# A change to a kernel

A Trainium2 kernel in raw Bass. Each change is traced through the code before it is run; then its result is given, and at the end why.

## The inputs

From the reference program:

~~~python
D_MODEL = 1024
BATCH = 1
SEQ = 1024
DEPTH = 1
N_META = 16
GRID_W = 64
HEAD_DIM = 64
N_Q_HEADS = 8
N_KV_HEADS = 2
GQA_GROUP = N_Q_HEADS // N_KV_HEADS
ATTN_WIDTH = N_Q_HEADS * HEAD_DIM
KV_WIDTH = N_KV_HEADS * HEAD_DIM
FOURIER_GROUPS = 8
FOURIER_GROUP_DIM = 64
FOURIER_WIDTH = FOURIER_GROUPS * FOURIER_GROUP_DIM
MIX_WIDTH = FOURIER_WIDTH + ATTN_WIDTH
IN_WIDTH = 2 * FOURIER_WIDTH + ATTN_WIDTH + 2 * KV_WIDTH + ATTN_WIDTH
SPLIT_POINTS = (FOURIER_WIDTH, 2 * FOURIER_WIDTH, 2 * FOURIER_WIDTH + ATTN_WIDTH,
                2 * FOURIER_WIDTH + ATTN_WIDTH + KV_WIDTH,
                2 * FOURIER_WIDTH + ATTN_WIDTH + 2 * KV_WIDTH)
Q_BLOCK = 128
ROPE_THETA = 10000.0
AXIS_ROT_DIM = HEAD_DIM // 2
AXIS_N_FREQ = AXIS_ROT_DIM // 2
EPS = 1e-6
PLE_DIM = 256
D_MIX = D_MODEL
RET_HEADS = 4
RET_HEAD_DIM = 128
RET_WIDTH = RET_HEADS * RET_HEAD_DIM
RET_CHUNK = 128
MLA_HEADS = 8
MLA_NOPE_DIM = 64
MLA_ROPE_DIM = 32
MLA_V_DIM = 64
MLA_Q_LORA = 384
def setup_inputs(seed=0):
    out = dict(first_inputs(seed))
    for name, value in second_inputs(seed + 1).items():
        if name != "x":
            out[name + "_2"] = value
    return out
def setup_inputs(seed=0):
    import zlib
    import numpy as np
    out = dict(_drawn_inputs(seed))
    spreads = {}
    factors = {'b_fmix': 3.725,
     'q_norm_g': 8.0,
     'k_norm_g': 8.0,
     'mla_q_norm_2': 7.703,
     'mla_kv_norm_2': 5.123,
     'ple_norm_2': 3.581,
     'b_ple_gate_2': 8.0,
     'ret_gn_w_2': 8.0}
    for name, (base, spread) in spreads.items():
        noise = np.random.default_rng([zlib.crc32(name.encode()), seed]).standard_normal(out[name].shape)
        drawn = base * np.exp(spread * noise) if base else spread * noise
        out[name] = __import__('jax').numpy.asarray(drawn.astype(out[name].dtype))
    for name, factor in factors.items():
        out[name] = (out[name] * factor).astype(out[name].dtype)
    return out
~~~

## The kernel

This version passes the check below. Parts that the changes do not touch are left out, as marked.

~~~python
from contextlib import ExitStack
import numpy as np
import concourse.bass as bass
from concourse import mybir
F32 = mybir.dt.float32
F32R = mybir.dt.float32r
BF16 = mybir.dt.bfloat16
I32 = mybir.dt.int32
ALU = mybir.AluOpType
ACT = mybir.ActivationFunctionType
AX = mybir.AxisListType
P = 128
T = 1024
META = 16
L = T + META
# ... lines 16 to 20 left out
NL = L // 2
# ... lines 22 to 29 left out
HALF = 512
# ... lines 31 to 33 left out
    at = len(LOADS)
# ... lines 35 to 60 left out
        self.sem, self.step, self.value, self.at, self.counted = sem, step, 0, {}, False
    def up(self, *names):
        self.value += self.step
        for n in names:
            assert not self.counted or self.at[n] == self.value, n
            self.at[n] = self.value
        return self.sem, self.step
    def on(self, name):
        return self.sem, self.at[name] if self.counted else self.at.get(name, self.step)
# ... lines 70 to 72 left out
    def then_inc(self, sem, by):
        return self
    def wait_ge(self, sem, value):
        return self
# ... lines 77 to 80 left out
def two_block_kernel(nc, xT, pT, pos, slabs, cols, squares, rope1, dft, wf, cd, outT):
    with ExitStack() as ctx:
        base = 16512
        top = 207 * 1024
        def at(name, shape, dt, kb):
            size = int(np.prod(shape[1:])) * (2 if dt == BF16 else 4)
            assert int(kb * 1024) + size <= top, (name, kb, size)
            return nc.alloc_sbuf_tensor_at(name, shape, dt, offset=base + int(kb * 1024))
# ... lines 89 to 98 left out
        TINY = at("tiny", [P, 64], F32, 26.5)
# ... lines 100 to 103 left out
        XH = at("xh", [P, KT, L], F32R, 27)
        XL = at("xl", [P, KT, L], F32R, 59.5)
        X = at("x", [P, KT, L], F32, 92)
        FT = at("ft", [P, 4, 1042], F32, 92)
        K1 = at("k1", [P, L], F32, 112.75)
        V1 = at("v1", [P, L + META], F32, 117)
        Q1 = at("q1", [P, 4, T], F32, 121.25)
        TMP = [at(f"tmp{j}", [P, L], F32, 137.5 + 4.125 * j) for j in range(5)]
        COS1 = at("cos1", [P, L], F32, 158.25)
        SIN1 = at("sin1", [P, L], F32, 162.5)
        GT = at("gt", [P, KT, T], F32, 166.75)
        RS = at("rs", [P, L], F32, 199)
        RBM = at("rbm", [P, P], F32, 204)
        GTH = [at(f"gth{j}", [P, T], F32, (199, 162.5)[j]) for j in range(2)]
        CT = at("ct", [P, MT5, NL], F32, 92)
        ST = at("st", [P, MT5, NL], F32, 102.25)
        FE = at("fe", [P, 4, NM + 1], F32, 137.5)
        FO = at("fo", [P, 4, NM + 1], F32, 146)
        WF = at("wf", [64, 512], F32, 108.5)
        CD = at("cd", [64, 2, P], F32, 110.5)
        WBD = at("wbd", [P, 2, 4, P], F32, 158)
        GA = at("ga", [P, MT5, 512], F32, 27)
        GB = at("gb", [P, MT5, 512], F32, 37)
        QSB = at("qsb", [P, NL], F32, 203.5)
        PSB = at("psb", [P, NL], F32, 162.5)
        PTH = [at(f"pth{j}", [P, 8, HALF], F32R, (27, 68.25)[j]) for j in range(2)]
        PTL = [at(f"ptl{j}", [P, 8, HALF], F32R, (43, 84.25)[j]) for j in range(2)]
        PM = [at(f"pm{j}", [P, 4, META], F32, 205.75 + 0.25 * j) for j in range(2)]
# ... lines 132 to 137 stand in the diff
        QST = [at(f"qst{j}", [P, T], F32R, (199, 101.25)[j]) for j in range(2)]
        PB = [at(f"pb{j}", [P, T], F32, (154.75, 158.75, 112.75, 116.75)[j]) for j in range(4)]
        SMC = at("smc", [P, 2, 4 * META], F32, 203)
        OT = [at(f"ot{j}", [P, HALF], F32, 162.75 + 2 * j) for j in range(2)]
        MH = at("mh", [P, KT, T], F32R, 27)
        ML = at("ml", [P, KT, T], F32R, 59)
        H = at("h", [P, KT, T], F32, 92)
        COS2 = at("cos2", [P, T], F32, 124)
        SIN2 = at("sin2", [P, T], F32, 128)
        COS3 = at("cos3", [P, T], F32, 132)
        SIN3 = at("sin3", [P, T], F32, 136)
        PI = at("pi", [P, T], I32, 140)
        ANG = at("ang", [P, T], F32, 144)
        KR_ = at("kround", [P, T], F32, 148)
        RED = at("red", [P, T], F32, 152)
        N1 = [at(f"n1{j}", [P, T], F32, 199 + 4 * j) for j in range(2)]
        ACC1 = at("acc1", [P, T], F32, 156)
        ACC2 = at("acc2", [P, T], F32, 164)
        RS1 = at("rs1", [P, T], F32, 160)
        MX = at("mx", [P, KT, T], F32, 140)
        GR = at("gr", [P, 4, T], F32, 156)
        RRAW = at("rraw", [P, T], F32, 172)
# ... lines 160 to 226 left out
        PS = [ctx.enter_context(nc.psum_tensor(f"ps{n}", [P, 2, HALF], F32)) for n in "abcd"]
        A, B, C, Dp = range(4)
        MUL, ADD, SUB, MAX = ALU.mult, ALU.add, ALU.subtract, ALU.max
        psum = signal("psum_written")
        acted = signal("act_written")
        vec = signal("dve_written")
        pooled = signal("pool_written")
# ... lines 234 to 256 left out
        def pieces(p, m):
            (a, _, _), (b, _, _), (c, _, _) = thirds(p, m)
            return [(0, 352, a), (352, 352, b), (704, T - 704, c[:, 0:T - 704]), (T, META, c[:, T - 704:L - 704])]
# ... lines 260 to 264 left out
        def project(e, s, blocks, xh, xl, outs, name, hi=None, lo=None, m=P, used=True, between=None, total=None, n=0):
# ... lines 266 to 268 left out
            for blk, kt in blocks:
# ... lines 270 to 272 left out
                for pas, (lw, xx) in enumerate(((wh, xh), (wh, xl), (wl, xh))):
# ... lines 274 to 277 left out
                    for o, c0, cn in outs:
                        t = e.matmul(o, lhsT=lw, rhs=xx(kt, c0, cn), start=n == 0, stop=n == total - 1,
                                     skip_group_check=True)
# ... lines 281 to 283 left out
        def split(e, s):
# ... lines 285 to 288 left out
            e.tensor_tensor(WH[j][:, :], RAW[:, j, :], ONE[:, 0:1].to_broadcast([P, 1024]), MUL
# ... lines 290 to 306 left out
        def token_sums(e, pair, tile, rhs, w, name, meta=False, bank=0, first=True, last=True):
            n = 9 if meta else 8
            for c in range(n):
                rows = P if c < 8 else META
                t = e.matmul(PS[pair][0:rows, bank, c * w:c * w + w], lhsT=tile[:, c * P:c * P + rows], rhs=rhs,
                             start=first and c == 0, stop=last, skip_group_check=True)
            t.then_inc(*psum.up(name))
        def token_root(e, pair, n, w, name, meta=False, off=0, bank=0):
            o = 18 * off
            t = e.activation(TOK[:, o:o + 8 * w], PS[pair][:, bank, 0:8 * w], ACT.Sqrt, scale=1.0 / n, bias=col("eps"))
            if meta:
                m = slice(o + 8 * w, o + 9 * w)
                t = e.activation(TOK[0:META, m], PS[pair][0:META, 0, 8 * w:9 * w], ACT.Sqrt, scale=1.0 / n,
                                 bias=col("eps", 0, 0, META))
            t.then_inc(*acted.up(name))
        def token_reciprocal(e, w, name, meta=False, off=0):
            o = 18 * off
            t = e.reciprocal(TOK[:, o:o + 8 * w], TOK[:, o:o + 8 * w])
            if meta:
                m = slice(o + 8 * w, o + 9 * w)
                t = e.reciprocal(TOK[0:META, m], TOK[0:META, m])
            t.then_inc(*vec.up(name))
        def repeat(e, src, w, rb, name, meta=False):
            t = e.activation(rb.rearrange("p (c n) -> p c n", n=P // w),
                             src[:, 0:8 * w].unsqueeze(2).to_broadcast([P, 8 * w, P // w]), ACT.Copy)
            if meta:
                t = e.activation(RBM[0:META, :].rearrange("p (c n) -> p c n", n=P // w),
                                 src[0:META, 8 * w:9 * w].unsqueeze(2).to_broadcast([META, w, P // w]), ACT.Copy)
            t.then_inc(*acted.up(name))
        def spread(e, pair, rb, name, meta=None):
            for c in range(8):
                t = e.transpose(PS[pair][:, c // 4, (c % 4) * P:(c % 4) * P + P], rb[:, c * P:c * P + P], SQC[:, 0, :])
            if meta is not None:
                t = e.transpose(PS[meta][:, 0, 0:META], RBM[0:META, :], SQC[0:META, 0, 0:META])
            t.then_inc(*psum.up(name))
        def place_all(e, pair, src, name, meta=None):
            for c in range(8):
                t = e.transpose(PS[pair][:, c // 4, (c % 4) * P:(c % 4) * P + P], src[:, c:c + 1].to_broadcast([P, P]),
                                SQC[:, 0, :])
            if meta is not None:
                t = e.transpose(PS[meta][:, 0, 0:META], src[0:META, 8:9].to_broadcast([META, P]),
                                SQC[0:META, 0, 0:META])
# ... lines 349 to 353 left out
        def half_sums(e, pair, tile, h, name, first=True, last=True):
            for c in range(4 * h, 4 * h + 4):
                t = e.matmul(PS[pair][:, h, c:c + 1], lhsT=tile[:, c * P:c * P + P], rhs=SQC[:, 1, 0:1],
                             start=first and c == 4 * h, stop=last, skip_group_check=True)
# ... lines 358 to 363 left out
        def half_spread(e, pair, src, h, name):
            for c in range(4):
                t = e.transpose(PS[pair][:, h, c * P:c * P + P], src[:, 4 * h + c:4 * h + c + 1].to_broadcast([P, P]),
# ... lines 367 to 378 left out
        def act_norm1(e):
# ... lines 380 to 384 left out
            for kt in range(KT):
# ... lines 386 to 388 left out
                e.activation(x_square(kt), X[:, kt, :], ACT.Square).then_inc(*acted.up(("x sq", kt)))
# ... lines 390 to 394 left out
            e.activation(RS[:, T:L], PS[Dp][:, 0, 0:META], ACT.Copy)
# ... lines 396 to 409 left out
        def dve_norm1(e):
# ... lines 411 to 414 left out
            for kt in range(1, KT):
# ... lines 416 to 418 left out
                e.tensor_tensor(TMP[4][:, :], TMP[4][:, :], x_square(kt), ADD).then_inc(*vec.up(("x sum", kt)))
# ... lines 420 to 423 left out
            for m in range(KT + 1):
                if m < KT:
# ... lines 426 to 428 left out
                    e.scalar_tensor_tensor(out=TMP[2 + m % 2][:, :], in0=X[:, m, :], scalar=col("norm_g", m),
# ... lines 430 to 440 left out
        def dve_f_in(e):
            x_ready(e)
            e.memset(FT[:, :, L:L + 2], 0.0).then_inc(*vec.up("ft zero"))
            for j in range(4):
                e.wait_ge(*psum.on(("f_in", j)))
                for c, n, o in pieces(*((A, C), (B, Dp))[j % 2]):
                    c = c + META if c < T else 0
# ... lines 448 to 451 left out
        def pe_f_in(e):
            e.wait_ge(*acted.on("x rs"))
            e.wait_ge(*split_done(S_IN1 + 1))
            for kt in range(KT):
                e.wait_ge(*acted.on(("x high", kt)))
                for pas in range(3):
                    if pas == 1:
                        e.wait_ge(*x_low(kt))
                    for j in range(2):
                        w = (WL if pas == 2 else WH)[j][:, kt * P:kt * P + P]
                        x = (XL if pas == 1 else XH)[:, kt, :]
                        for o, c0, cn in thirds(*((A, C), (B, Dp))[j]):
                            t = e.matmul(o, lhsT=w, rhs=x[:, c0:c0 + cn], start=kt == 0 and pas == 0,
                                         stop=kt == KT - 1 and pas == 2, skip_group_check=True)
# ... lines 466 to 473 left out
        def act_head_in(e, j):
# ... lines 475 to 487 left out
            w = L if j == 0 else T
# ... lines 489 to 507 left out
        def dve_turn(e, j):
            w, g = (L, "k_g") if j == 0 else (T, "q_g")
# ... lines 510 to 524 left out
            e.tensor_tensor(t1[:, 0:w], t1[:, 0:w], t2[:, 0:w], ADD).then_inc(*vec.up(("sum turned", j)))
# ... lines 526 to 528 left out
        def dve_head_out(e, j):
# ... lines 530 to 532 left out
            if j == 0:
                e.tensor_tensor(K1[:, T:L], t1[:, T:L], PS[Dp][:, 0, 0:META], MUL)
# ... lines 535 to 554 left out
        def act_heads(e):
# ... lines 556 to 559 left out
            t = e.activation(V1[:, L:L + META], o, ACT.Copy)
# ... lines 561 to 596 left out
        def dve_gate(e, m):
            e.wait_ge(*acted.on(("gate", m)))
            e.scalar_tensor_tensor(out=GT[:, m, :], in0=GTH[m % 2][:, :], scalar=1.0, in1=both((A, B)[m % 2]),
                                   op0=ADD, op1=MUL).then_inc(*vec.up(("gate", m)))
        def pe_mixes(e):
# ... lines 602 to 604 left out
            for a in range(2):
                t = e.matmul(PS[C][:, a, :], lhsT=CD[:, a, :], rhs=WF[:, :], start=True, stop=True,
                             skip_group_check=True)
# ... lines 608 to 610 left out
            e.wait_ge(*psum.on("mixes"))
            load(e, "ct", CT[:, :, :], dft[0].rearrange("(m p) n -> p m n", p=P))
            load(e, "st", ST[:, :, :], dft[1].rearrange("(m p) n -> p m n", p=P))
        def dve_fold(e):
            e.wait_ge(*vec.on(("heads", 4)))
            e.tensor_tensor(FE[:, :, 0:NM], FT[:, :, 0:NM], FT[:, :, L:L - NM:-1], ADD)
            e.tensor_tensor(FO[:, :, 0:NM], FT[:, :, 0:NM], FT[:, :, L:L - NM:-1], SUB).then_inc(*vec.up("ft folded"))
            e.wait_ge(*vec.on("ft folded"))
            e.memset(WBD[:, :, :, :], 0.0).then_inc(*vec.up("wbd zero"))
            e.wait_ge(*vec.on("wbd zero"))
            e.wait_ge(*psum.on("mixes"))
            for a in range(2):
                for h in range(2):
                    rows = slice(64 * h, 64 * h + 64)
                    t = e.tensor_copy(WBD[rows, a, :, 64 * h:64 * h + 64],
                                      PS[C][rows, a, :].rearrange("p (j two c) -> p j two c", two=2, c=64)[:, :, h, :])
            t.then_inc(*vec.up("wbd"))
        def mixed_pair(mt):
            return (A, B, C, Dp)[mt % 4]
        def four_pair(n):
            return (B, A)[n % 2] if n < 6 else (C, Dp)[n - 6]
        def fourier_free(e, n):
# ... lines 633 to 639 stand in the diff
            e.wait_ge(*vec.on(("gate", 7)))
            e.wait_ge(*vec.on("wbd"))
            for mt in range(MT5):
                w = min(P, NM - mt * P)
                p = mixed_pair(mt)
                if mt >= 4:
                    e.wait_ge(*acted.on(("mixed", mt - 4)))
                for a, F_ in enumerate((FE, FO)):
                    for ct in range(4):
                        t = e.matmul(PS[p][0:w, a, ct * P:ct * P + P], lhsT=F_[:, ct, mt * P:mt * P + w],
                                     rhs=WBD[:, a, ct, :], start=True, stop=True, skip_group_check=True)
                t.then_inc(*psum.up(("mixed", mt)))
            e.wait_ge(*acted.on(("mixed", MT5 - 1)))
            e.wait_ge(*landed["ct"].on("all"))
            e.wait_ge(*landed["st"].on("all"))
            for n in range(8):
                if n == 2:
                    pe_values_in(e)
                if n == 5:
                    e.wait_ge(*acted.on(("k both", 1)))
                    pe_meta_scores(e, 0)
                if n == 7:
# ... lines 662 to 666 left out
                c0, cn = h * (NL // 2), NL // 2
                for a, (G_, TB) in enumerate(((GA, CT), (GB, ST))):
                    for mt in range(MT5):
                        w = min(P, NM - mt * P)
                        t = e.matmul(PS[p][:, a, 0:cn], lhsT=G_[0:w, mt, dt * P:dt * P + P],
                                     rhs=TB[0:w, mt, c0:c0 + cn], start=mt == 0, stop=mt == MT5 - 1,
                                     skip_group_check=True)
                t.then_inc(*psum.up(("four", n)))
        def act_fourier(e):
# ... lines 676 to 681 left out
            for kv in range(2):
# ... lines 683 to 685 left out
                e.activation(KHH[kv][mine, :], K1[mine, :], ACT.Copy).then_inc(*acted.up(("k high", kv)))
                e.activation(KHH[kv][rest, :], K1[mine, :], ACT.Copy).then_inc(*acted.up(("k both", kv)))
            for n in range(7):
                act_four(e, n)
                if n == 1:
                    act_values_in(e)
                if n == 4:
                    act_meta_scores(e, 0)
        def act_four(e, n):
            cn = NL // 2
            e.wait_ge(*psum.on(("four", n)))
            if n >= 1:
                e.wait_ge(*vec.on(("four", n - 1)))
            e.activation(QSB[:, 0:cn], PS[four_pair(n)][:, 1, 0:cn], ACT.Copy).then_inc(*acted.up(("four", n)))
        def dve_fourier(e):
            for kv in range(2):
                mine, rest = slice(64 * kv, 64 * kv + 64), slice(64 - 64 * kv, 128 - 64 * kv)
                e.wait_ge(*acted.on(("k high", kv)))
                e.tensor_tensor(KLL[kv][mine, :], K1[mine, :], KHH[kv][mine, :], SUB)
                e.tensor_tensor(KLL[kv][rest, :], K1[mine, :], KHH[kv][mine, :], SUB).then_inc(*vec.up(("k low", kv)))
            dve_stage_first(e)
            for n in range(7):
                dve_four(e, n)
# ... lines 709 to 715 stand in the diff
            p = PS[four_pair(n)]
            k0 = META - 1 if h == 0 else 0
            k1 = cn if h == 0 else cn - 1
            e.wait_ge(*acted.on(("four", n)))
            e.scalar_tensor_tensor(out=PSB[:, 0:cn], in0=p[:, 0, 0:cn], scalar=col("b_fmix", dt), in1=QSB[:, 0:cn],
                                   op0=ADD, op1=SUB).then_inc(*vec.up(("four minus", n)))
            r0 = c0 + 1 + k0 - META
            seg = GT[:, dt, r0:r0 + cn - k0]
            e.wait_ge(*vec.on(("four minus", n)))
            e.scalar_tensor_tensor(out=seg, in0=PSB[:, k0:cn], scalar=0.5, in1=seg, op0=MUL, op1=MUL)
            e.scalar_tensor_tensor(out=PSB[:, cn:2 * cn], in0=p[:, 0, 0:cn], scalar=col("b_fmix", dt),
                                   in1=QSB[:, 0:cn], op0=ADD, op1=ADD).then_inc(*vec.up(("four", n)))
            seg = GT[:, dt, T - (c0 + k1):T - (c0 + 1) + 1]
            e.wait_ge(*vec.on(("four", n)))
            e.scalar_tensor_tensor(out=seg, in0=PSB[:, cn + k1 - 1:cn - 1:-1], scalar=0.5, in1=seg,
                                   op0=MUL, op1=MUL).then_inc(*vec.up(("four gated", n)))
        NU, NG = 64, 16
        LAG, AHEAD = 3, 7
        MXM, NB, RSA, RSM, RI = (TINY[:, 4 * n:4 * n + 4] for n in range(1, 6))
        MXT = TINY[:, 24:32]
        scale1 = HD ** -0.5
        v_both = [PS[C][:, :, :].rearrange("p a (k c) -> p (a k) c", c=P)[:, :, 64 * kv:64 * kv + 64] for kv in range(2)]
        v_meta = [PS[Dp][0:2 * META, 0, 64 * kv:64 * kv + 64] for kv in range(2)]
        def pe_values_in(e):
            for kt in range(8):
                e.transpose(PS[C][:, kt // 4, (kt % 4) * P:(kt % 4) * P + P], V1[:, kt * P:kt * P + P], SQC[:, 0, :])
            e.transpose(PS[Dp][0:2 * META, 0, 0:P], V1[:, T:L + META], SQC[:, 0, :]).then_inc(*psum.up("v turned"))
        def act_values_in(e):
            e.wait_ge(*psum.on("v turned"))
            for kv in range(2):
                e.activation(VS1[kv][:, 0:8, 0:64], v_both[kv], ACT.Copy)
                e.activation(VS1[kv][0:2 * META, 8, 0:64], v_meta[kv], ACT.Copy).then_inc(*acted.up(("v high", kv)))
        def dve_values_in(e):
            e.wait_ge(*acted.on(("v high", 1)))
            for kv in range(2):
                e.tensor_tensor(VS1[kv][:, 0:8, 64:128], v_both[kv], VS1[kv][:, 0:8, 0:64], SUB)
                t = e.tensor_tensor(VS1[kv][0:2 * META, 8, 64:128], v_meta[kv], VS1[kv][0:2 * META, 8, 0:64], SUB)
            t.then_inc(*vec.up("v low"))
        def dve_stage_first(e):
            e.tensor_scalar(QST[0][0:64, :], Q1[0:64, 0, :], 1.0, None, MUL).then_inc(*vec.up(("q high", 0)))
            e.wait_ge(*vec.on(("q high", 0)))
            e.tensor_tensor(QST[0][64:128, :], Q1[0:64, 0, :], QST[0][0:64, :], SUB).then_inc(*vec.up(("q", 0)))
        def pool_stage_high(e, n):
            tile, s = divmod(n, 2)
            mine = slice(64 * s, 64 * s + 64)
            if n >= 2:
                e.wait_ge(*psum.on(("s", 8 * n - 9)))
                e.wait_ge(*psum.on(("meta s", 2 * n - 3)))
            e.wait_ge(*pooled.now())
            e.tensor_tensor(QST[s][mine, :], Q1[mine, tile, :], ONE[mine, 0:1].to_broadcast([64, T]), MUL
                            ).then_inc(*pooled.up(("q high", n)))
            e.wait_ge(*pooled.now())
        def pool_stage_low(e, n):
            tile, s = divmod(n, 2)
            mine, rest = slice(64 * s, 64 * s + 64), slice(64 - 64 * s, 128 - 64 * s)
            e.wait_ge(*pooled.now())
            e.tensor_tensor(QST[s][rest, :], Q1[mine, tile, :], QST[s][mine, :], SUB).then_inc(*pooled.up(("q", n)))
            e.wait_ge(*pooled.now())
        def staged(n):
            return (pooled if n else vec).on(("q", n))
        def pe_meta_scores(e, g):
            s = (g // 2) % 2
            e.wait_ge(*staged(g // 2))
# ... lines 779 to 791 stand in the diff
            s, qt = (u // 8) % 2, u % 8
            q = QST[s][:, qt * P:qt * P + P]
            if qt == 0:
                e.wait_ge(*staged(u // 8))
            if u >= 2:
                e.wait_ge(*acted.on(("exp", u - 2)))
            for h in range(2):
                c = slice(h * HALF, h * HALF + HALF)
                e.matmul(PS[u % 2][:, h, :], lhsT=q, rhs=KHH[s][:, c], start=True, stop=False, skip_group_check=True)
                t = e.matmul(PS[u % 2][:, h, :], lhsT=q, rhs=KLL[s][:, c], start=False, stop=True,
                             skip_group_check=True)
            t.then_inc(*psum.up(("s", u)))
        def pe_turns(e, u):
            e.wait_ge(*pooled.on(("p", u)))
            for h in range(2):
                if u >= 1:
                    e.wait_ge(*vec.on(("p low", u - 1, h)))
                for kt in range(4):
                    c = (4 * h + kt) * P
                    t = e.transpose(PS[C][:, h, kt * P:kt * P + P], PB[u % 4][:, c:c + P], SQC[:, 0, :])
# ... lines 812 to 818 stand in the diff
        def pe_values(e, g, third):
            s = (g // 2) % 2
            for n in range(6 * third, min(6 * third + 6, 17)):
                kt, hl = divmod(n, 2)
                rows = slice(0, P) if kt < 8 else slice(0, 2 * META)
                rh = (PTH, PTL)[hl][g % 2][:, kt, :] if kt < 8 else PMT[:, :]
                if n == 0:
                    e.wait_ge(*vec.on(("p low", 4 * g + 3, 1)))
                    if g >= 1:
                        e.wait_ge(*vec.on(("out", g - 1)))
                if n == 16:
                    e.wait_ge(*acted.on(("meta turned", g)))
                t = e.matmul(PS[Dp][:, 1, :], lhsT=VS1[s][rows, kt, :], rhs=rh, start=n == 0, stop=n == 16,
                             skip_group_check=True)
            if third == 2:
                t.then_inc(*psum.up(("out", g)))
        def pe_attention(e):
            for u in range(NU + AHEAD):
                g, phase = divmod(u - AHEAD, 4)
                if g >= 0 and phase == 1:
                    pe_meta_turn(e, g)
                if 0 <= u - LAG < NU:
                    pe_turns(e, u - LAG)
                if u + 1 < NU:
                    pe_scores(e, u + 1)
                if g >= 0 and phase < 3:
                    pe_values(e, g, phase)
                if u % 4 == 2 and u < NU - 4:
                    pe_meta_scores(e, u // 4 + 1)
        def act_exps(e, u):
            v, g = u % 4, u // 4
            e.wait_ge(*vec.on(("bias", u)))
            if u >= 4:
                e.wait_ge(*psum.on(("turned", u - 4, 1)))
            e.activation(PB[v][:, :], both(u % 2), ACT.Exp, scale=scale1, bias=NB[:, v:v + 1],
                         accum_out=RSA[:, v:v + 1]).then_inc(*acted.up(("exp", u)))
            if v == 0 and g >= 2:
                e.wait_ge(*pooled.on(("meta parts", g - 2)))
            e.activation(PM[g % 2][:, v, :], SMC[:, g % 2, v * META:v * META + META], ACT.Exp, scale=scale1,
                         bias=NB[:, v:v + 1], accum_out=RSM[:, v:v + 1]).then_inc(*acted.up(("exps", u)))
        def act_parts(e, u):
            v, g = u % 4, u // 4
            for h in range(2):
                e.wait_ge(*psum.on(("turned", u, h)))
                if v == 0 and h == 0 and g >= 2:
                    e.wait_ge(*psum.on(("out", g - 2)))
# ... lines 865 to 875 stand in the diff
                if 0 <= u - LAG < NU:
                    act_parts(e, u - LAG)
                if u < NU:
                    act_exps(e, u)
                if u == 0:
                    act_four(e, 7)
                if g >= 0 and phase == 1:
                    e.wait_ge(*psum.on(("meta turned", g)))
                    if g >= 1:
                        e.wait_ge(*psum.on(("out", g - 1)))
                    e.activation(PMT[:, :], PS[Dp][0:2 * META, 0, :], ACT.Copy).then_inc(*acted.up(("meta turned", g)))
                if g == NG - 1 and phase < 3:
                    act_first_half(e, phase)
                if g >= 0 and phase == 3:
                    s = (g // 2) % 2
                    mine, rest = slice(64 * s, 64 * s + 64), slice(64 - 64 * s, 128 - 64 * s)
                    e.wait_ge(*psum.on(("out", g)))
                    if g >= 2:
                        e.wait_ge(*pooled.on(("gated", g - 2)))
                    e.activation(OT[g % 2][mine, :], PS[Dp][rest, 1, :], ACT.Copy).then_inc(*acted.up(("out low", g)))
                if u % 4 == 2 and u < NU - 4:
                    act_meta_scores(e, u // 4 + 1)
        def act_first_half(e, x):
# ... lines 899 to 908 stand in the diff
            e.tensor_reduce(MXM[:, v:v + 1], both(u % 2), AX.X, MAX).then_inc(*vec.up(("max", u)))
            e.wait_ge(*vec.on(("max", u)))
            e.tensor_scalar(NB[:, v:v + 1], MXM[:, v:v + 1], MXT[:, 4 * (g % 2) + v:4 * (g % 2) + v + 1], -scale1,
                            MAX, MUL).then_inc(*vec.up(("bias", u)))
        def dve_norms(e, u):
            v = u % 4
            e.wait_ge(*acted.on(("exps", u)))
            e.tensor_scalar(RI[:, v:v + 1], RSA[:, v:v + 1], RSM[:, v:v + 1], 2.0, ADD, MUL
                            ).then_inc(*vec.up(("all sum", u)))
            e.wait_ge(*vec.on(("all sum", u)))
            e.reciprocal(RI[:, v:v + 1], RI[:, v:v + 1]).then_inc(*vec.up(("one over", u)))
        def dve_parts(e, u):
            v, g = u % 4, u // 4
            for h in range(2):
                e.wait_ge(*acted.on(("p high", u, h)))
                e.tensor_tensor(PTL[g % 2][:, 4 * h:4 * h + 4, v * P:v * P + P],
                                PS[C][:, h, :].rearrange("p (k q) -> p k q", q=P),
                                PTH[g % 2][:, 4 * h:4 * h + 4, v * P:v * P + P], SUB
                                ).then_inc(*vec.up(("p low", u, h)))
        def dve_outputs(e, g):
            s = (g // 2) % 2
            mine = slice(64 * s, 64 * s + 64)
            e.wait_ge(*acted.on(("out low", g)))
            e.tensor_tensor(OT[g % 2][mine, :], OT[g % 2][mine, :], PS[Dp][mine, 1, :], ADD
                            ).then_inc(*vec.up(("out", g)))
        def dve_attention(e):
            for u in range(NU + AHEAD):
                g, phase = divmod(u - AHEAD, 4)
                if u < NU:
                    dve_maxima(e, u)
                if 0 < u - 1 < NU:
                    dve_norms(e, u - 1)
                if u == 0:
                    dve_norms(e, 0)
                    dve_four(e, 7)
# ... lines 944 to 950 stand in the diff
            e.wait_ge(*vec.on("v low"))
            for u in range(NU + AHEAD + 1):
# ... lines 953 to 961 stand in the diff
                    pool_stage_high(e, u // 8 + 1)
                if u < NU and u % 8 == 3 and u < NU - 8:
                    pool_stage_low(e, u // 8 + 1)
                if u >= AHEAD + 4 and (u - AHEAD) % 4 == 0:
                    pool_gate(e, (u - AHEAD) // 4 - 1)
# ... lines 967 to 973 stand in the diff
            e.wait_ge(*pooled.on(("meta high", g)))
            e.tensor_tensor(PMS[g % 2][:, :, META:2 * META], PM[g % 2][:, :, :], hi, SUB
                            ).then_inc(*pooled.up(("meta parts", g)))
        def pool_gate(e, g):
            tile, s, c0 = g // 4, (g // 2) % 2, (g % 2) * HALF
            mine = slice(64 * s, 64 * s + 64)
            seg = GT[mine, tile + 4, c0:c0 + HALF]
            e.wait_ge(*vec.on(("out", g)))
            e.wait_ge(*pooled.now())
            e.tensor_tensor(seg, OT[g % 2][mine, :], seg, MUL).then_inc(*pooled.up(("gated", g)))
            e.wait_ge(*pooled.now())
        def mh(kt, c, n):
            return MH[:, kt, c:c + n]
        def ml(kt, c, n):
            return ML[:, kt, c:c + n]
        def act_split_half(e, src, h, name, tiles=range(KT)):
            for m in tiles:
                e.activation(half(MH[:, m, :], h), half(src[:, m, :], h), ACT.Copy).then_inc(*acted.up((name, "high", m, h)))
        def dve_split_half(e, src, h, name, tiles=range(KT)):
            for m in tiles:
                e.wait_ge(*acted.on((name, "high", m, h)))
# ... lines 995 to 1002 left out
        def dve_angles(e, inv, pi, ang, kround, red, name):
            e.tensor_scalar(ang, pi, col(inv), None, MUL).then_inc(*vec.up((name, 0)))
            e.wait_ge(*vec.on((name, 0)))
            e.tensor_scalar(kround, ang, 1.0 / TWO_PI, MAGIC, MUL, ADD).then_inc(*vec.up((name, 1)))
            e.wait_ge(*vec.on((name, 1)))
            e.tensor_scalar(kround, kround, MAGIC, None, SUB).then_inc(*vec.up((name, 2)))
            for n, c in enumerate((C1, C2, C3)):
                e.wait_ge(*vec.on((name, 2 + n)))
                e.scalar_tensor_tensor(out=red, in0=kround, scalar=-c, in1=ang if n == 0 else red, op0=MUL, op1=ADD
                                       ).then_inc(*vec.up((name, 3 + n)))
        def dve_angles_end(e, red, name):
            e.wait_ge(*vec.on((name, 5)))
            e.tensor_scalar(red, red, PI_LO, -PI_LO, ALU.min, MAX).then_inc(*vec.up((name, "red")))
# ... lines 1016 to 1052 left out
        def act_out1(e):
            act_split_half(e, GT, 1, "mix1", range(KT - 1))
            e.wait_ge(*pooled.on(("gated", NG - 1)))
# ... lines 1056 to 1077 left out
        def sync_residual(e):
            e.wait_ge(*psum.on(("out", NG - 1)))
# ... lines 1080 to 1098 left out
        def dve_out1(e):
            e.wait_ge(*psum.on(("out", NG - 1)))
            dve_split_half(e, GT, 0, "mix1", (0, 1))
            dve_outputs(e, NG - 1)
            dve_split_half(e, GT, 0, "mix1", range(2, KT))
            dve_split_half(e, GT, 1, "mix1")
            for n in range(16):
# ... lines 1106 to 1108 left out
                e.tensor_tensor(half(H[:, m, :], h), half(H[:, m, :], h), quarter(n), ADD).then_inc(*vec.up(("h1", n)))
# ... lines 1110 to 1134 left out
                else:
                    e.wait_ge(*vec.on(("acc1", n - 1)))
                    e.tensor_tensor(half(ACC1, h), half(ACC1, h), half(RS1, n % 2), ADD)
                    e.scalar_tensor_tensor(out=half(ACC2, h), in0=half(RS1, n % 2), scalar=GSQ[:, m:m + 1],
                                           in1=half(ACC2, h), op0=MUL, op1=ADD).then_inc(*vec.up(("acc1", n)))
# ... lines 1140 to 1186 left out
        def pe_retention(e, h):
# ... lines 1188 to 1215 left out
            for n in range(NCH - 1):
                t = e.matmul(place(C, n), lhsT=RKN[:, n, :], rhs=RVN[:, n, :], start=True, stop=True,
                             skip_group_check=True)
            t.then_inc(*psum.up(("ret u", h)))
            e.wait_ge(*vec.on(("rq", h)))
            for n in range(NCH):
                t = e.matmul(place(Dp, n), lhsT=chunk(RK, n), rhs=chunk(RQ, n), start=True, stop=True,
                             skip_group_check=True)
# ... lines 1224 to 1231 left out
            for n in range(NCH):
                e.matmul(place(A, n), lhsT=RVN[:, n, :], rhs=chunk(RT1, n), start=n % 4 == 0, stop=False,
                         skip_group_check=True)
            e.wait_ge(*vec.on(("states", h)))
            for n in range(NCH):
                t = e.matmul(place(A, n), lhsT=chunk(RV, n), rhs=chunk(RRAW, n), start=False, stop=True,
                             skip_group_check=True)
# ... lines 1239 to 1303 left out
        def dve_turn2(e, dst, h, name):
# ... lines 1305 to 1309 left out
            e.tensor_tensor(dst[:, :], dst[:, :], RT1[:, :], ADD).then_inc(*vec.up((name, h)))
        def dve_retention(e, h):
# ... lines 1312 to 1332 left out
            e.scalar_tensor_tensor(out=GR[:, h, :], in0=RTH[:, :], scalar=1.0, in1=both(B), op0=ADD, op1=MUL
# ... lines 1334 to 1338 left out
            e.tensor_tensor(chunks(RRAW[:, :]), chunks(RQ[:, :]), RX[:, h, :].unsqueeze(1).to_broadcast([P, NCH, CH]), MUL)
            e.wait_ge(*psum.on(("ret scores", h)))
            e.tensor_tensor(chunks(RT1[:, :]), PS[Dp][:, :, :].rearrange("p a (n c) -> p (a n) c", c=CH),
                            RX[:, h + 4, :].unsqueeze(1).to_broadcast([P, NCH, CH]), MUL
# ... lines 1343 to 1345 left out
            for n in range(NCH - 1):
                e.wait_ge(*vec.on(("state", h, n)))
                e.scalar_tensor_tensor(out=chunk(RV, n + 1), in0=chunk(RV, n), scalar=col("gch", h), in1=place(C, n),
                                       op0=MUL, op1=ADD
# ... lines 1350 to 1356 left out
            if h in (1, 2):
                e.wait_ge(*acted.on(("lora", h)))
                e.tensor_tensor(LSQ[:, :], LSQ[:, :], RTH[:, :], ADD).then_inc(*vec.up("q sq two" if h == 1 else "q sq sum"))
# ... lines 1360 to 1366 left out
        def pe_gn_mean(e, n):
            e.wait_ge(*vec.on(("ret out", n)))
            for h in range(2):
                t = e.matmul(PS[C][:, h, :], lhsT=SQC[:, 3, :], rhs=MX[:, n, h * HALF:h * HALF + HALF],
                             start=True, stop=True, skip_group_check=True)
# ... lines 1372 to 1445 left out
        def dve_latents(e):
            e.wait_ge(*acted.on(("lora", 4)))
            e.tensor_tensor(LSQ[:, :], LSQ[:, :], RTH[:, :], ADD).then_inc(*vec.up("kv sq sum"))
# ... lines 1449 to 1463 left out
            e.tensor_tensor(KRR[64:96, :], KRR[64:96, :], LSQ[64:96, :], ADD).then_inc(*vec.up("kr"))
# ... lines 1465 to 1555 left out
        def pe_mla_scores(e, U):
# ... lines 1557 to 1571 left out
            for b in range((n + HALF - 1) // HALF):
# ... lines 1573 to 1575 left out
                e.matmul(o, lhsT=QH[:, q0:q0 + P], rhs=KH[:, c], start=True, stop=False, skip_group_check=True)
                e.matmul(o, lhsT=QH[:, q0:q0 + P], rhs=KL[:, c], start=False, stop=False, skip_group_check=True)
                t = e.matmul(o, lhsT=QL[:, q0:q0 + P], rhs=KH[:, c], start=False, stop=not diag,
                             skip_group_check=True)
                if diag:
                    if U == 0:
                        e.wait_ge(*vec.on("mask"))
                    t = e.matmul(PS[U % 2][:, b, q0 - c.start:q0 - c.start + P], lhsT=CMB[:, 1, :], rhs=CMB[:, 0, :],
                                 start=False, stop=True, skip_group_check=True)
            t.then_inc(*psum.up(("ms", U)))
        def dve_mla_maxima(e, U):
            v, n = U % 4, U % 8 * P + P
            e.wait_ge(*psum.on(("ms", U)))
            e.tensor_reduce(MXM[:, v:v + 1], both(U % 2)[:, 0:n], AX.X, MAX).then_inc(*vec.up(("mmax", U)))
# ... lines 1590 to 1599 left out
        def dve_mla_norms(e, U):
            v = U % 4
            e.wait_ge(*acted.on(("mexp", U)))
            e.reciprocal(RI[:, v:v + 1], RSA[:, v:v + 1]).then_inc(*vec.up(("mone over", U)))
        def pool_mla_norms(e, U):
            v, n = U % 4, U % 8 * P + P
            e.wait_ge(*vec.on(("mone over", U)))
            e.tensor_tensor(LPB[U % 8][:, 0:n], LPB[U % 8][:, 0:n], RI[:, v:v + 1].to_broadcast([P, n]), MUL
# ... lines 1608 to 1639 left out
        def pe_mla_out(e, U):
# ... lines 1641 to 1647 left out
            for kt in range(nk):
                c0 = max(0, kt - 4 * g) * P
                for hl, Pt in enumerate((LTH, LTL)):
                    t = e.matmul(PS[Dp][:, 1, c0:HALF], lhsT=VS2[h % 2][:, kt, :], rhs=Pt[:, kt, c0:HALF],
                                 start=kt == 0 and hl == 0, stop=kt == nk - 1 and hl == 1, skip_group_check=True)
# ... lines 1653 to 1660 left out
        def dve_mla_out(e, U):
# ... lines 1662 to 1664 left out
            e.tensor_tensor(MX[mine, 4 + h // 2, g * HALF:g * HALF + HALF], MOT[mine, :], PS[Dp][mine, 1, :], ADD
# ... lines 1666 to 1752 left out
        def pool_key_rotary(e, low):
            key = KRR[64:96, :]
            e.wait_ge(*vec.on("kr low"))
            for r in (64, 96):
# ... lines 1757 to 1760 left out
                else:
                    e.tensor_tensor(QKS[1][2][r:r + 32, :], key, ONE[64:96, 0:1].to_broadcast([32, T]), MUL
# ... lines 1763 to 1812 left out
        def pe_h2_sum(e, m, h):
            e.wait_ge(*vec.on(("h2 pair", m, h)))
            for c in range(4):
                t = e.matmul(PS[Dp][:, h, c:c + 1], lhsT=SQ8[:, m, c * P:c * P + P], rhs=SQC[:, 1, 0:1],
                             start=m == 0 and c == 0, stop=m == KT - 2, skip_group_check=True)
# ... lines 1818 to 1872 left out
        def dve_out2(e):
            dve_split_half(e, MX, 0, "mix2", LATE)
            dve_split_half(e, MX, 1, "mix2", EARLY + LATE)
            for n in range(16):
                h, m = divmod(n, 8)
                e.wait_ge(*acted.on(("o2 sq", n)))
                if m:
                    if m >= 2:
                        e.wait_ge(*vec.on(("acc3", n - 1)))
                    e.tensor_tensor(half(ACC3, h), half(ACC3, h), half(RS2, n % 2), ADD).then_inc(*vec.up(("acc3", n)))
# ... lines 1883 to 1904 left out
        def dve_h2(e, m, h):
# ... lines 1906 to 1911 left out
            e.tensor_tensor(x, x, o, ADD).then_inc(*vec.up(("h2", m, h)))
# ... lines 1913 to 1925 left out
        def dve_pair(e, m, h):
            e.wait_ge(*acted.on(("h2 sq", m + 1, h)))
            e.tensor_tensor(SQ8[:, m, :], SQ8[:, m, :], SQ8[:, m + 1, :], ADD).then_inc(*vec.up(("h2 pair", m, h)))
        NCK = DFF // 256
        NKT = DFF // P // 2
        WEIGHTS = {1: ((0, 0), (1, 1), ADD), 2: ((1, 0), (1, 1), ADD), 3: ((0, 0),), 4: ((1, 1),),
                   5: ((0, 0), (0, 1), ADD), 6: ((0, 0), (1, 0), SUB), 7: ((0, 1), (1, 1), SUB)}
        TOKENS = {1: ((0, 0), (1, 1), ADD), 2: ((0, 0),), 3: ((0, 1), (1, 1), SUB), 4: ((1, 0), (0, 0), SUB),
                  5: ((1, 1),), 6: ((0, 0), (0, 1), ADD), 7: ((1, 0), (1, 1), ADD)}
# ... lines 1935 to 1999 left out
        def act_high(e, n):
# ... lines 2001 to 2010 left out
            e.activation(WRH[n % NW][:, :], x, ACT.Copy).then_inc(*acted.up(("high part", n)))
        def pool_low(e, n):
            e.wait_ge(*acted.on(("high part", n)))
            x = WRF[n % NW][:, :] if summed(n) else weight_blocks(n)[0]
            e.tensor_tensor(WRL[n % NW][:, :], x, WRH[n % NW][:, :], SUB).then_inc(*pooled.up(("low", n)))
        def dve_low(e, n):
            e.wait_ge(*acted.on(("high part", n)))
# ... lines 2018 to 2095 left out
        def pe_up_unit(e, n):
# ... lines 2097 to 2112 left out
            for kt in range(4):
                high, low, _ = x_product(p, kt)
                for pas, (wt, x) in enumerate(((WRH, high), (WRH, low), (WRL, high))):
                    t = e.matmul(o, lhsT=wt[n % NW][:, kt * P:kt * P + P], rhs=x,
                                 start=kt == 0 and pas == 0 and p not in (7, 6), stop=kt == 3 and pas == 2,
                                 skip_group_check=True)
# ... lines 2119 to 2128 left out
        def dve_added(e, n):
            c, w, p = UNITS[n]
            def add(m, l, x, op=ADD):
# ... lines 2132 to 2162 left out
        def dve_gated(e, c, m):
            f = HF[c % 2][m][:, :]
            e.wait_ge(*acted.on(("tanh", c, m)))
            e.scalar_tensor_tensor(out=f, in0=TH[:, :], scalar=1.0, in1=f, op0=ADD, op1=MUL
# ... lines 2167 to 2178 left out
        def dve_half_sums(e, c):
            for m in range(2):
# ... lines 2181 to 2184 left out
                e.tensor_tensor(half_sum(c, m), half(f, 0), half(f, 1), ADD).then_inc(*vec.up(("half sum", c, m)))
# ... lines 2186 to 2253 left out
        def pe_down_unit(e, i):
# ... lines 2255 to 2259 left out
            for m in range(4):
# ... lines 2261 to 2268 left out
                for pas, (wt, x) in enumerate(((WRH[n % NW], BH), (WRH[n % NW], BL), (WRL[n % NW], BH))):
                    t = e.matmul(down_bank(q, m), lhsT=wt[:, m * P:m * P + P], rhs=x[slot(i)][:, :],
                                 start=kt == 0 and pas == 0 and p != 7, stop=kt == NKT - 1 and pas == 2,
                                 skip_group_check=True)
# ... lines 2273 to 2285 left out
        def dve_sum(e, q, m):
            x = down_bank(q, m)
            def add(i, l, op=ADD):
# ... lines 2289 to 2465 left out
        def dve_f_sum(e, h, x):
# ... lines 2467 to 2469 left out
            e.tensor_tensor(half(FSUM, h), half(FSUM, h), FSQ[x % 2][:, :], ADD).then_inc(*vec.up(("f sum", h, x)))
# ... lines 2471 to 2592 left out
        def dve_h3(e, m, h):
            if m < KT:
# ... lines 2595 to 2600 left out
                e.tensor_tensor(x, x, f, ADD).then_inc(*vec.up(("h3", m, h)))
# ... lines 2602 to 2607 left out
        def dve_end(e):
# ... lines 2609 to 2631 left out
            for n in range(16):
# ... lines 2633 to 2644 left out
                e.scalar_tensor_tensor(out=o, in0=o, scalar=1.0, in1=half(EB[:, m, :], h), op0=ADD, op1=MUL
                                       ).then_inc(*vec.up(("out", "gated", m, h)))
                e.wait_ge(*vec.on(("out", "gated", m, h)))
                e.scalar_tensor_tensor(out=x, in0=o, scalar=0.5, in1=x, op0=MUL, op1=ADD
# ... lines 2649 to 2657 left out
        def pool_end(e):
            for m in range(1, 8):
# ... lines 2660 to 2662 left out
                e.tensor_tensor(ESUM[:, :], ESUM[:, :], E2[m % 2][:, :], ADD).then_inc(*pooled.up(("e sum", m)))
        def sync_program(e):
            load(e, "cols", COLS[:, :], cols)
            for kt in range(KT):
                load(e, f"x{kt}", X[:, kt, :], xT[kt])
# ... lines 2668 to 2761 left out
def shape_constants():
# ... lines 2763 to 2782 left out
    ang = np.concatenate([ang, np.zeros((META, HD // 2))], axis=0).T
# ... lines 2784 to 2786 left out
    dft = np.stack([np.cos(2 * np.pi * ((m * l) % L) / L), np.sin(2 * np.pi * ((m * l) % L) / L)]) / np.sqrt(L * 64.0)
# ... lines 2788 to 2797 left out
    vec = {"zeta": zeta, "gch": gch, "inv_ret": inv_ret[:, None], "inv_mla": inv_mla[:, None],
           "sgn_ret": half[:, None], "sgn_mla": sgn_mla[:, None], "eps": np.full((P, 1), EPS),
           "halfpi": np.full((P, 1), np.pi / 2)}
# ... lines 2801 to 2841 left out
def kernel(**inputs):
# ... lines 2843 to 2845 left out
    sq, rope1, dft, cd, vec = shape_constants()
    xm = np.concatenate([a["x"][0], a["meta_tokens"]], axis=0)
    xT = np.ascontiguousarray(xm.T.reshape(KT, P, L))
# ... lines 2849 to 2872 left out
~~~

## The check

Each version is built for the chip and then run in the instruction-level simulator with its race detector on. The run must end, and the outputs must be finite and agree with the reference within bounds. A version can fail by a data race, a semaphore race, a deadlock, NaN or inf, wrong values, a read of memory that it has not written, or a refusal by the build. The simulator fills memory that was never written with NaN and refuses most reads of bytes that still belong to an earlier tile. The race detector takes semaphore waits and drains, with what follows from them, as order. Queue order serves between TensorE's matmuls and transposes, except in the row-tile case below; on another engine it does not order a compute instruction's write after an earlier compute instruction's read, whatever the distance. It also counts as data races, when nothing orders them, two engines on one PSUM bank and 32-partition quadrant, reads included; two matmuls from different row tiles of one tiling mode into one bank and quadrant; and two Pool instructions in which different Q7 cores both read or both write the same 16 partitions, the cores being counted from each operand's start partition. A wait on an engine's compute instruction covers its earlier compute instructions. Most reads of SBUF or PSUM bytes last written under another tensor's name are refused, padding included.

## Change 1, to the kernel above

~~~diff
--- before.py
+++ after.py
@@ -132,6 +132,7 @@
         KHH = [at(f"khh{j}", [P, L], F32R, 137.5 + 8.25 * j) for j in range(2)]
         KLL = [at(f"kll{j}", [P, L], F32R, 141.625 + 8.25 * j) for j in range(2)]
         PMS = [at(f"pms{j}", [P, 4, 2 * META], F32R, (206.25, 203.5)[j]) for j in range(2)]
+        KMETA = [at(f"kmeta{j}", [P, 2, 1056], F32R, 137.5 + 8.25 * j) for j in range(2)]
         PMX = [at(f"pmx{j}", [P, 4, 2 * META], F32, (206.25, 203.5)[j]) for j in range(2)]
         PMT = at("pmt", [2 * META, HALF], F32R, 108.5)
         VS1 = [at(f"vs1{j}", [P, 9, P], F32R, 59 + 4.625 * j) for j in range(2)]
@@ -633,7 +634,7 @@
             if n == 6:
                 e.wait_ge(*vec.on("v low"))
             elif n == 7:
-                e.wait_ge(*acted.on(("meta s", 0)))
+                e.wait_ge(*vec.on(("meta s", 0)))
             elif n >= 2:
                 e.wait_ge(*vec.on(("four", n - 2)))
         def pe_fourier(e):
@@ -709,7 +710,7 @@
                 if n == 1:
                     dve_values_in(e)
                 if n == 4:
-                    dve_meta_max(e, 0)
+                    dve_meta_scores(e, 0)
         def dve_four(e, n):
             dt, h = divmod(n, 2)
             c0, cn = h * (NL // 2), NL // 2
@@ -779,13 +780,11 @@
             if g >= 3:
                 e.wait_ge(*acted.on(("meta turned", g - 3)))
             elif g >= 1:
-                e.wait_ge(*acted.on(("meta s", g - 1)))
+                e.wait_ge(*vec.on(("meta s", g - 1)))
             for v in range(4):
                 c0 = (4 * (g % 2) + v) * P
-                o = PS[Dp][:, 0, v * META:v * META + META]
-                e.matmul(o, lhsT=QST[s][:, c0:c0 + P], rhs=KHH[s][:, T:L], start=True, stop=False,
-                         skip_group_check=True)
-                t = e.matmul(o, lhsT=QST[s][:, c0:c0 + P], rhs=KLL[s][:, T:L], start=False, stop=True,
+                t = e.matmul(PS[Dp][:, 0, 2 * v * META:2 * v * META + 2 * META].rearrange("p (a b) -> p a b", b=META),
+                             lhsT=QST[s][:, c0:c0 + P], rhs=KMETA[s][:, :, T:L], start=True, stop=True,
                              skip_group_check=True)
             t.then_inc(*psum.up(("meta s", g)))
         def pe_scores(e, u):
@@ -812,7 +811,7 @@
                 t.then_inc(*psum.up(("turned", u, h)))
         def pe_meta_turn(e, g):
             e.wait_ge(*pooled.on(("meta parts", g)))
-            e.wait_ge(*acted.on(("meta s", min(g + 2, NG - 1))))
+            e.wait_ge(*vec.on(("meta s", min(g + 2, NG - 1))))
             for x in range(4):
                 t = e.transpose(PS[Dp][0:2 * META, 0, x * P:x * P + P], PMX[g % 2][:, x, :], SQC[:, 0, :])
             t.then_inc(*psum.up(("meta turned", g)))
@@ -865,11 +864,15 @@
                 e.activation(PTH[g % 2][:, 4 * h:4 * h + 4, v * P:v * P + P],
                              PS[C][:, h, :].rearrange("p (k q) -> p k q", q=P), ACT.Copy
                              ).then_inc(*acted.up(("p high", u, h)))
+        def meta_product(part):
+            return PS[Dp][:, 0, 0:8 * META].rearrange("p (v a b) -> p v a b", a=2, b=META)[:, :, part, :]
+        def meta_scores(g):
+            return SMC[:, g % 2, :].rearrange("p (a b) -> p a b", b=META)
         def act_meta_scores(e, g):
             e.wait_ge(*psum.on(("meta s", g)))
             if g >= 2:
                 e.wait_ge(*vec.on(("meta max", g - 2)))
-            e.activation(SMC[:, g % 2, :], PS[Dp][:, 0, 0:4 * META], ACT.Copy).then_inc(*acted.up(("meta s", g)))
+            e.activation(meta_scores(g), meta_product(0), ACT.Copy).then_inc(*acted.up(("meta s high", g)))
         def act_attention(e):
             for u in range(NU + AHEAD):
                 g, phase = divmod(u - AHEAD, 4)
@@ -899,10 +902,11 @@
             e.wait_ge(*psum.on(("out", NG - 2)))
             e.wait_ge(*pooled.on(("gated", NG - 2 if x == 2 else NG - 5)))
             act_split_half(e, GT, 0, "mix1", range(3 * x, min(3 * x + 3, KT)))
-        def dve_meta_max(e, g):
-            e.wait_ge(*acted.on(("meta s", g)))
-            e.tensor_reduce(MXT[:, 4 * (g % 2):4 * (g % 2) + 4], SMC[:, g % 2, :].rearrange("p (a b) -> p a b", b=META),
-                            AX.X, MAX).then_inc(*vec.up(("meta max", g)))
+        def dve_meta_scores(e, g):
+            e.wait_ge(*acted.on(("meta s high", g)))
+            e.tensor_tensor(meta_scores(g), meta_scores(g), meta_product(1), ADD).then_inc(*vec.up(("meta s", g)))
+            e.wait_ge(*vec.on(("meta s", g)))
+            e.tensor_reduce(MXT[:, 4 * (g % 2):4 * (g % 2) + 4], meta_scores(g), AX.X, MAX).then_inc(*vec.up(("meta max", g)))
         def dve_maxima(e, u):
             v, g = u % 4, u // 4
             e.wait_ge(*psum.on(("s", u)))
@@ -944,7 +948,7 @@
                 if g >= 1 and phase == 0:
                     dve_outputs(e, g - 1)
                 if u % 4 == 3 and u < NU - 4:
-                    dve_meta_max(e, u // 4 + 1)
+                    dve_meta_scores(e, u // 4 + 1)
                 if 0 <= u - LAG < NU:
                     dve_parts(e, u - LAG)
         def pool_attention(e):
@@ -953,9 +957,10 @@
                 v, g = u % 4, u // 4
                 if u < NU:
                     e.wait_ge(*vec.on(("one over", u)))
-                    e.tensor_tensor(PB[v][:, :], PB[v][:, :], RI[:, v:v + 1].to_broadcast([P, T]), MUL)
+                    e.tensor_tensor(PB[v][:, :], PB[v][:, :], RI[:, v:v + 1].to_broadcast([P, T]), MUL
+                                    ).then_inc(*pooled.up(("p", u)))
                     e.tensor_tensor(PM[g % 2][:, v, :], PM[g % 2][:, v, :], RI[:, v:v + 1].to_broadcast([P, META]), MUL
-                                    ).then_inc(*pooled.up(("p", u)))
+                                    ).then_inc(*pooled.up(("meta p", u)))
                 if u < NU and v == 3:
                     pool_meta_parts(e, g)
                 if u < NU and u % 8 == 1 and u < NU - 8:
@@ -967,7 +972,7 @@
         def pool_meta_parts(e, g):
             if g >= 2:
                 e.wait_ge(*psum.on(("meta turned", g - 2)))
-            e.wait_ge(*pooled.on(("p", 4 * g + 3)))
+            e.wait_ge(*pooled.on(("meta p", 4 * g + 3)))
             hi = PMS[g % 2][:, :, 0:META]
             e.tensor_tensor(hi, PM[g % 2][:, :, :], ONE[:, 0:1].unsqueeze(2).to_broadcast([P, 4, META]), MUL
                             ).then_inc(*pooled.up(("meta high", g)))
~~~

### Trace

1. Hunks in order.
 - Allocation: `KMETA[j]`, F32R `[P,2,1056]`, laid over `KHH[j]` and `KLL[j]`.
 - `fourier_free(7)`: waits on vec "meta s" 0 instead of acted.
 - `dve_fourier`, n = 4: calls `dve_meta_scores(0)`.
 - `pe_meta_scores`: one 32-column matmul per v into `Dp` bank 0, columns 0:128. Its waits for g = 1, 2 move to vec.
 - `pe_meta_turn`: waits on vec "meta s".
 - `act_meta_scores`: copies product 0 into `SMC` and signals "meta s high".
 - `dve_meta_scores`: adds product 1 from PSUM, then reduces.
 - `dve_attention`: call renamed.
 - Pool: "p" now rises on the `PB` multiply, and a new "meta p" on the `PM` multiply.
 - `pool_meta_parts`: waits on "meta p".

2. `KMETA` addresses. `KHH` rows take 1040·4 = 4160 B. `KLL[0]` starts 4.125 KiB = 4224 B later, which is 1056·4. `KMETA[:, 0, T:L]` is therefore `KHH[:, T:L]`, and `KMETA[:, 1, T:L]` is `KLL[:, T:L]`. `KMETA[0]` covers 137.5..145.75 and `KMETA[1]` covers 145.75..154, below `PB[0]` at 154.75. No new space is used. The 16 padding words (1040..1055) of each half are not among the elements read.

3. Do those bytes count as another tensor's? The check refuses most reads under another name. They are last written as `KHH`/`KLL` and never as `KMETA`. The printed passing code also has a read under another name: `pe_meta_turn` transposes `PMX[g % 2]`, and those bytes are last written in `pool_meta_parts`, through `PMS`. `PMS` and `PMX` have equal extents, while `KMETA` spans two tensors. Overlay views made by `alloc_sbuf_tensor_at` are thus read successfully in one case. The difference in extent leaves a residual risk that the printed lines do not settle.

4. Are the `KMETA` contents ready? PE at n = 5 waits acted "k both" 1, which covers both `KHH` tiles on all partitions. `staged(0)` waits vec ("q", 0), issued after both "k low" increments, so `KLL` is complete. `K1[:, T:L]` feeds both. Ready.

5. Operands and arithmetic. rhs is `[P,2,16]` with outer step 1056; output is `[P,2,16]`, columns 32v..32v+31, so v = 3 ends at 127 in one bank. Each v is a single matmul with start and stop. The Trainium skill's PSUM page says `first_mm` clears bits over the bank, not data, so later v's do not damage earlier results. Product 0 is (q high + q low)·k high, and product 1 the same with k low, as the two-pass accumulation gave. `meta_product(part)` picks columns 32v+16·part; ACT copies part 0 and DVE adds part 1, all shaped `[P,4,16]`. The DVE add has one PSUM input, which is legal. Values agree up to rounding.

6. Can ACT and DVE meet on `Dp` bank 0? For one g, DVE waits "meta s high", so the ACT read is over. The ACT copy into `PMT` for g waits psum "meta turned" g, whose transposes wait vec "meta s" g+2. DVE's next read, g+3, follows `pe_meta_scores(g+3)`, which waits acted "meta turned" g. For g = 5: transposes follow DVE's 7, and scores 8 follow the ACT copy of 5. Near the end, g = 13, 14, 15 all wait vec "meta s" 15, after which DVE has no meta read. Transposes of 14 follow `pe_values(13, 2)`, where n = 16 waits acted "meta turned" 13. No pair is left loose.

7. Can PE overwrite the bank under DVE? g = 1 and 2 wait vec "meta s" g-1. For g = 3, acted "meta turned" 0 follows transposes that waited vec "meta s" 2, and g = 15 reaches 14 through "meta turned" 12. `four` 7 writes `Dp` after vec "meta s" 0. Scores 1, issued at u = 2, follow `pe_scores(3)`, which waits exp 1, hence bias 1, which DVE issues after `dve_four(e, 7)`. At n = 5, could scores 0 hit DVE's `v_meta` read? The n = 4 pass already waited vec ("four", 2), and DVE issues that after `dve_values_in`. Ordered.

8. `SMC`. DVE writes in place after "meta s high"; the wait covers ACT's earlier exps reading the same half. DVE waits its own "meta s" before the reduce. ACT exps of group g wait bias, which follows the sum in DVE order. ACT's rewrite for g+2 waits "meta max" g, after the add. The older ACT reads are two groups back and lie behind the unchanged chain through bias, exps and "meta turned".

9. Is a cycle introduced? In the Fourier part, PE's scores 0 at n = 5 need only earlier work; ACT copies after `act_four(4)`, and DVE adds after `dve_four(4)`; PE needs the sum only at n = 7. In attention, `pe_meta_turn(g)` is at PE u = 4g+8 and needs DVE's sum g+2 at u = 4g+7. That needs ACT's copy at u = 4g+6 and PE's scores of u = 4g+6. Before it, DVE's `dve_outputs(g-1)` needs "out low" g-1 from ACT u = 4g+6, itself after PE u = 4g+5. Every producer is earlier. For g = 0: PE 8, DVE 7, ACT 6, PE 6. The last groups need sum 15, DVE u = 59, while PE reaches turn 13 at u = 60. No cycle.

10. Earlier "p". PE needs only `PB`, finished by the increment. The suspect is `RI[:, v]`: Pool's `PM` multiply for u now lies after "p" u, while DVE rewrites the column in `dve_norms(u+4)`. That waits exps(u+4). In iteration u+4, ACT first runs `act_parts(u+1)`, waiting psum "turned" u+1, which PE issued after pooled ("p", u+1). A wait on that covers Pool's earlier `PM` multiply of u. For u = 0: norms 4, exps 4, parts 1, "p" 1, then `PM` 0. For u = 59: norms 63, parts 60, "p" 60. Closed.

11. `PM` and names. `pool_meta_parts(g)` waits ("meta p", 4g+3), which covers the group's four multiplies. ACT rewrites `PM` for g+2 after "meta parts" g. `now()` and `on` follow the recounted values. PE's printed waits on acted "meta s" have all moved to vec, and DVE's is now on acted "meta s high"; whether an omitted line keeps one cannot be read here. No semaphore gains a second incrementing engine.

12. Weighing. The orders for `Dp` bank 0, `SMC` and `RI` all close. The riskiest new access is `rhs=KMETA[s][:, :, T:L]`: its data are ordered by `staged` and "k both", and its reading through an overlay resembles `PMX` over `PMS`. A refusal of that read is the chief remaining doubt. The forecast is a pass.

Verdict before the run: it passes the check (chance of passing: 72 in 100).

### Result

The version read memory that it had not written, or went out of bounds.

~~~text
RuntimeError: Attempt to read data for sbuf tensor kmeta0_102 (id: 60) accessed memory that's potentially conflicting with
  - khh0_96 (line 88, 
~~~

## Trying a fix

Step 3 found this: the message names `kmeta0_102` as the reader and `khh0_96` as the conflicting tensor, then is cut off. One allocation per `j` must own both halves, with `KHH` and `KLL` as its views. Rows of `L` words leave no padding under an older name.

~~~diff
--- before.py
+++ after.py
@@ -130,8 +130,8 @@
         PTL = [at(f"ptl{j}", [P, 8, HALF], F32R, (43, 84.25)[j]) for j in range(2)]
         PM = [at(f"pm{j}", [P, 4, META], F32, 205.75 + 0.25 * j) for j in range(2)]
-        KHH = [at(f"khh{j}", [P, L], F32R, 137.5 + 8.25 * j) for j in range(2)]
-        KLL = [at(f"kll{j}", [P, L], F32R, 141.625 + 8.25 * j) for j in range(2)]
+        KMETA = [at(f"kmeta{j}", [P, 2, L], F32R, 137.5 + 8.25 * j) for j in range(2)]
+        KHH = [KMETA[j][:, 0, :] for j in range(2)]
+        KLL = [KMETA[j][:, 1, :] for j in range(2)]
         PMS = [at(f"pms{j}", [P, 4, 2 * META], F32R, (206.25, 203.5)[j]) for j in range(2)]
-        KMETA = [at(f"kmeta{j}", [P, 2, 1056], F32R, 137.5 + 8.25 * j) for j in range(2)]
         PMX = [at(f"pmx{j}", [P, 4, 2 * META], F32, (206.25, 203.5)[j]) for j in range(2)]
         PMT = at("pmt", [2 * META, HALF], F32R, 108.5)
~~~

Every printed write and read of the keys now goes through `kmeta0` or `kmeta1`, and the span from `KHH` to `KLL` is fully written. Each tile takes 8320 B, within the 8448 B step. Slicing a view again is already done with `RI`. Remaining risks are a left-out use of `KHH` that needs a tensor, `KLL` starting 64 B lower, and a later fault that the refusal hid. A pass is likely. Chance of passing: 84 in 100.

The patched version passed the check.

The pass confirms that one owner for both halves ends the refusal and that no second fault lay behind it; the patched version was not run on a chip. The program does the same as before, except that `KLL` starts 64 B lower, so the patch quiets the name rule rather than adding order. It gives up nothing of the change. The dense rows were not tested alone, so they are not shown to be needed.

## Why change 1 failed

The deciding rule is the check's own statement: most reads of bytes last written under another tensor's name are refused. Neither order nor values enter. Before the change, each half was written and read under one name, and its own matmul read it.

A chip would read the intended words. The Trainium skill's SBUF page describes an operand as a start address with step and count pairs, with no tensor name. The writes are ordered before the read by ("k both", 1) and `staged(0)`.

The trace in hindsight. Step 3 found the exact place: the bytes are "never" written as `KMETA`. It then set the rule aside because `PMX` reads bytes written through `PMS`, and step 12 reduced it to "chief remaining doubt". One accepted alias was taken as evidence for another without knowing why it is accepted. The step itself noted a difference: `PMS[j]` and `PMX[j]` have the same offset, shape and size, while `KMETA[j]` spans two tensors. What lets the old pair through, no printed line or message shows. The printed rule, the three allocations and the one read were enough to forecast a refused read.

Step 4 closed on readiness alone, which is right but does not answer a name check. The recounts in steps 2, 5, 9 and 10 hold: 8448 B per `KMETA`, columns up to 127, turn 13 at u = 60 after sum 15 at u = 59, and `RI` protected through "turned" u+1.

To carry over. When a change adds an allocation over existing ones in order to read them as one operand, check under which name those bytes were last written. An accepted alias does not vouch for another one as long as it is not known why it is accepted.
